# A change to a kernel

A Trainium2 kernel in raw Bass. Each change is traced through the code before it is run; then its result is given, and at the end why.

## The inputs

From the reference program:

~~~python
D_MODEL = 1024
BATCH = 1
SEQ = 512
DEPTH = 2
GRID_W = 64
CTX_LEN = 256
ROPE_BASE = 10000.0
ALPHA = (2 * DEPTH) ** 0.25
BETA = (8 * DEPTH) ** -0.25
N_EVEN = (DEPTH + 1) // 2
N_ODD = DEPTH // 2
Q_BLOCK = 128
EPS = 1e-5
NEG = -1e30
H_MLA = 8
MLA_NOPE = 64
MLA_ROPE = 32
MLA_V = 64
MLA_Q_LORA = 384
MLA_KV_LORA = 256
H_RET = 4
RET_DK = 128
RET_DV = 128
RET_CHUNK = 128
AB_IN = MLA_Q_LORA + MLA_KV_LORA + MLA_ROPE + 2 * H_RET * RET_DK + 2 * H_RET * RET_DV
AB_MIX = H_MLA * MLA_V + H_RET * RET_DV
H_M = 8
M_DK = 64
M_DV = 128
M_CHUNK = 64
CONV_W = 3
M_IN = 2 * H_M * M_DK + 2 * H_M * M_DV + 4 * H_M
M_MIX = H_M * M_DV
D_FF = -(-8 * D_MODEL // (3 * 256)) * 256
kernel_name = 'hybrid_mla_retention_mlstm_dit'
_drawn_inputs = setup_inputs
def setup_inputs(seed: int = 0) -> dict:
    key = jax.random.key(seed)
    ks = jax.random.split(key, 24)
    f32 = jnp.float32
    D = D_MODEL
    def nrm(k, shape, s):
        return s * jax.random.normal(k, shape, f32)
    ret_base = jnp.log1p(-(2.0 ** (-5.0 - jnp.arange(H_RET, dtype=f32))))
    f_lin = jnp.linspace(3.0, 6.0, H_M, dtype=f32)
    zeros_h = jnp.zeros((H_M,), f32)
    gate_base = jnp.stack([zeros_h, f_lin, zeros_h, f_lin])
    return {
        'x': nrm(ks[0], (BATCH, SEQ, D), 1.0),
        'c': nrm(ks[1], (BATCH, D), 1.0),
        'ctx': nrm(ks[2], (BATCH, CTX_LEN, D), 1.0),
        'c_ctx': nrm(ks[3], (D,), 1.0),
        'mod_w': nrm(ks[4], (DEPTH, D, 6 * D), 0.5 * D ** -0.5),
        'mod_b': nrm(ks[5], (DEPTH, 6 * D), 0.02),
        'ln_g': 1.0 + nrm(ks[6], (DEPTH, 2, D), 0.02),
        'ln_b': nrm(ks[7], (DEPTH, 2, D), 0.02),
        'ffn_w_in': nrm(ks[8], (DEPTH, D, 2 * D_FF), D ** -0.5),
        'ffn_w_out': nrm(ks[9], (DEPTH, D_FF, D), BETA * D_FF ** -0.5),
        'ab_w_in': nrm(ks[10], (N_EVEN, D, AB_IN), D ** -0.5),
        'mla_q_norm': 1.0 + nrm(ks[11], (N_EVEN, MLA_Q_LORA), 0.02),
        'mla_w_uq': nrm(ks[12], (N_EVEN, MLA_Q_LORA, H_MLA * (MLA_NOPE + MLA_ROPE)), MLA_Q_LORA ** -0.5),
        'mla_kv_norm': 1.0 + nrm(ks[13], (N_EVEN, MLA_KV_LORA), 0.02),
        'mla_w_ukv': nrm(ks[14], (N_EVEN, MLA_KV_LORA, H_MLA * (MLA_NOPE + MLA_V)), MLA_KV_LORA ** -0.5),
        'ret_log_decay': ret_base * (1.0 + nrm(ks[15], (N_EVEN, 2, H_RET), 0.05)),
        'ab_w_out': nrm(ks[16], (N_EVEN, AB_MIX, D), BETA * AB_MIX ** -0.5),
        'm_w_in': nrm(ks[17], (N_ODD, D, M_IN), D ** -0.5),
        'm_conv_w': nrm(ks[18], (N_ODD, CONV_W, 2 * H_M * M_DK), CONV_W ** -0.5),
        'm_conv_b': nrm(ks[19], (N_ODD, 2 * H_M * M_DK), 0.02),
        'm_gate_b': gate_base[None] + nrm(ks[20], (N_ODD, 4, H_M), 0.1),
        'm_norm_g': 1.0 + nrm(ks[21], (N_ODD, M_MIX), 0.02),
        'm_w_out': nrm(ks[22], (N_ODD, M_MIX, D), BETA * M_MIX ** -0.5),
    }
def setup_inputs(seed=0):
    import zlib
    import numpy as np
    out = dict(_drawn_inputs(seed))
    spreads = {}
    factors = {'ctx': 3.534,
     'c_ctx': 2.898,
     'mod_b': 4.931,
     'mla_q_norm': 8.0,
     'mla_w_uq': 8.0,
     'mla_kv_norm': 8.0,
     'mla_w_ukv': 3.29,
     'ret_log_decay': 3.245,
     'm_conv_b': 8.0,
     'm_norm_g': 8.0}
    for name, (base, spread) in spreads.items():
        noise = np.random.default_rng([zlib.crc32(name.encode()), seed]).standard_normal(out[name].shape)
        drawn = base * np.exp(spread * noise) if base else spread * noise
        out[name] = __import__('jax').numpy.asarray(drawn.astype(out[name].dtype))
    for name, factor in factors.items():
        out[name] = (out[name] * factor).astype(out[name].dtype)
    return out
~~~

## The kernel

This version passes the check below. Parts that the changes do not touch are left out, as marked.

~~~python
from contextlib import ExitStack
import numpy as np
import concourse.bass as bass
from concourse import mybir
F32 = mybir.dt.float32
F32R = mybir.dt.float32r
ALU = mybir.AluOpType
ACT = mybir.ActivationFunctionType
AX = mybir.AxisListType
P = 128
D = 1024
KD = D // P
LAT, CTX = 512, 256
T = LAT + CTX
TT = T // P
LT = LAT // P
GRID_W = 64
ROPE_BASE = 10000.0
DEPTH = 2
ALPHA = (2 * DEPTH) ** 0.25
EPS = 1e-5
# ... lines 22 to 26 left out
H_M, M_DK, M_DV = 8, 64, 128
# ... lines 28 to 41 left out
V_C, V_CC, V_LG, V_LB = 0, 8, 16, 48
V_QN, V_KVN, V_CW, V_CB, V_NG = 80, 83, 85, 109, 117
# ... lines 44 to 47 left out
K_ID, K_ONE, K_RR, K_RM = 0, 128, 256, 384
# ... lines 49 to 87 left out
def build(nc, x, c, ctx, c_ctx, mod_w, mod_b, ln_g, ln_b, ffn_w_in, ffn_w_out, ab_w_in, mla_q_norm, mla_w_uq,
# ... lines 89 to 91 left out
    def sb(name, shape, dt=F32, at=None):
        return (at or es).enter_context(nc.sbuf_tensor(name, shape, dt))
# ... lines 94 to 98 left out
    def sem(name):
        return es.enter_context(nc.semaphore(name))
    kc = sb("kc", [P, K_BASE])
    ident, ones = kc[:, K_ID:K_ID + P], kc[:, K_ONE:K_ONE + P]
    rot_ret, rot_mla = kc[:, K_RR:K_RR + P], kc[:, K_RM:K_RM + P]
    selx = under(("selx", [P, KD, T], F32R))
    xT = sb("xT", [P, KD, T])
    ring = sb("ring", [P, RING, UNIT])
    vcol = sb("vcol", [P, P])
# ... lines 108 to 112 left out
    again = sb("again", [P, 64])
    epsc = sb("epsc", [P, 1])
# ... lines 115 to 119 left out
    lnm, lnr, s1, s2 = (lnbuf[:, i, :] for i in range(4))
# ... lines 121 to 123 left out
    ph = phase()
# ... lines 125 to 148 left out
    ph = phase()
# ... lines 150 to 165 left out
    ph = phase()
# ... lines 167 to 198 left out
    ph = phase()
# ... lines 200 to 211 left out
    ph = phase()
# ... lines 213 to 225 left out
    ph = phase()
# ... lines 227 to 236 left out
    ph.close()
    def w_part(s, part):
        return wsplit[:, (s + 2) % RING, part, :]
# ... lines 240 to 250 stand in the diff
              ("out1", N_OUT), ("ffn1", N_FFN))
    NB = {}
    UB = {}
# ... lines 254 to 273 left out
    ZB = (0, KD + 3 * KD)
# ... lines 275 to 286 left out
    landed = [sem(f"landed{i}") for i in range(RING)]
    consts_in, tabs_in, x_in, wq_in, wkv_in, gate_in = (sem(s) for s in ("consts_in", "tabs_in", "x_in", "wq_in", "wkv_in", "gate_in"))
    unit_done = sem("unit_done")
    vec_T, vec_ev, scol_ok, xT_mm, xT_ev = (sem(s) for s in ("vec_T", "vec_ev", "scol_ok", "xT_mm", "xT_ev"))
    mod_row, mod_T = sem("mod_row"), sem("mod_T")
    mod_ev = sem("mod_ev")
    input_full, input_hi, input_lo, xa_done, gains_ok = (sem(s) for s in ("input_full", "input_hi", "input_lo", "xa_done", "gains_ok"))
    ln_sub, ln_subp = sem("ln_sub"), sem("ln_subp")
    ip_ev, sq_made, rms_mm, rms_ln, rms_ready, cq_norm = (sem(s) for s in ("ip_ev", "sq_made", "rms_mm", "rms_ln", "rms_ready", "cq_norm"))
    rope_mm, rope_ev, rope_done, rg_ready = (sem(s) for s in ("rope_mm", "rope_ev", "rope_done", "rg_ready"))
    strip_in, strip_exp = sem("strip_in"), sem("strip_exp")
    ret_s, ret_p, ret_o, ret_ev, ret_var, ret_rstd = (sem(s) for s in ("ret_s", "ret_p", "ret_o", "ret_ev", "ret_var", "ret_rstd"))
    mp_mm, mp_ev, mrope_mm, mrope_ev, mrope_done, qr_cp = (sem(s) for s in ("mp_mm", "mp_ev", "mrope_mm", "mrope_ev", "mrope_done", "qr_cp"))
    att_s, att_nmx, att_exp, att_t, att_tA, att_tB, att_o, att_n = (sem(s) for s in ("att_s", "att_nmx", "att_exp", "att_t", "att_tA", "att_tB", "att_o", "att_n"))
    oT_mm, oT_hi, oT_ev, z_ev = sem("oT_mm"), sem("oT_hi"), sem("oT_ev"), sem("z_ev")
    ln_sq, ln_sum1, ln_sum2, ln_mm, ln_mean, ln_var, ln_rstd, ln_norm, x_new = (sem(s) for s in ("ln_sq", "ln_sum1", "ln_sum2", "ln_mm", "ln_mean", "ln_var", "ln_rstd", "ln_norm", "x_new"))
    z_hi, z_lo, z_cols, late_gate = (sem(s) for s in ("z_hi", "z_lo", "z_cols", "late_gate"))
    hi_made, lo_made, ffn_tile, silu_done, h_done, uhi_done, ulo_done = (sem(s) for s in ("hi_made", "lo_made", "ffn_tile", "silu_done", "h_done", "uhi_done", "ulo_done"))
    kr_hi, qk_hi, qk_lo, att_r, att_p = (sem(s) for s in ("kr_hi", "qk_hi", "qk_lo", "att_r", "att_p"))
    gate_w, gate_mm, gate_ev, f_ev, conv_done, silu_ev, vg_ev, pad_ok = (sem(s) for s in ("gate_w", "gate_mm", "gate_ev", "f_ev", "conv_done", "silu_ev", "vg_ev", "pad_ok"))
    ls_in, ls_ln, rows_ok, floor_in, floor_ok, tr_mm, tr_ev = (sem(s) for s in ("ls_in", "ls_ln", "rows_ok", "floor_in", "floor_ok", "tr_mm", "tr_ev"))
    row_zero, nx_hi, nx_lo, wr_in, wr_exp, qr_in, qx_hi, qx_lo, sel_ok = (sem(s) for s in ("row_zero", "nx_hi", "nx_lo", "wr_in", "wr_exp", "qr_in", "qx_hi", "qx_lo", "sel_ok"))
    m_kt, m_kw, m_mb, mexp, msel, m_qb, m_q, m_s, m_p, m_u, m_st = (sem(s) for s in ("m_kt", "m_kw", "m_mb", "mexp", "msel", "m_qb", "m_q", "m_s", "m_p", "m_u", "m_st"))
# ... lines 310 to 316 stand in the diff
    RET_TILES = [(j, 0) for j in range(TT)] + [(j, 1) for j in range(LT, TT)]
    ATT_LAG = 3
    def paT_at(j, seg):
        return (j * LAT, LAT) if seg == 0 else (TT * LAT + (j - LT) * CTX, CTX)
# ... lines 321 to 331 left out
    M_SCALE, R_SCALE, A_SCALE = M_DK ** -0.5, RET_D ** -0.5, DQ ** -0.5
# ... lines 333 to 355 left out
    NORM_ENDS = (2, 4, 6, 8)
# ... lines 357 to 359 left out
    def _(sp):
        def unit(n, dst, src):
            sp.dma_start(dst, src).then_inc(landed[n % RING], 16)
        def slot_free(n):
            if n >= RING:
                direct, i = freed_by[n - RING]
                sp.wait_ge(unit_done if direct else lo_made, i + 1)
# ... lines 367 to 374 left out
        for f, c0 in enumerate(F_COLS):
# ... lines 376 to 380 left out
            if f == RING:
                sp.wait_ge(xT_mm, KD)
                sp.dma_start(cosR[:, :, :], consts[:, K_COSR:K_COSR + 2 * LAT].rearrange("p (a t) -> p a t", a=2)).then_inc(tabs_in, 16)
                sp.dma_start(cosM[:, :, :], consts[:, K_COSM:K_COSM + 2 * LAT].rearrange("p (a t) -> p a t", a=2)).then_inc(tabs_in, 16)
                sp.dma_start(rel[:, :], consts[:, K_REL:K_REL + REL_W]).then_inc(tabs_in, 16)
                sp.dma_start(lgc[:, 0, :], ret_log_decay[0].rearrange("a h -> (a h)").partition_broadcast(P)).then_inc(tabs_in, 16)
                w_q = mla_w_uq[0].rearrange("(k p) (h d) -> k p h d", p=P, h=H_MLA)
                for k in range(KQ):
                    for c0, a, b in ((Q_ROPE, NOPE, DQ), (Q_NOPE, 0, NOPE)):
                        dst = wuq[:, k, c0:c0 + H_MLA * (b - a)].rearrange("p (h d) -> p h d", h=H_MLA)
                        sp.dma_start(dst, w_q[k, :, :, a:b]).then_inc(wq_in, 16)
# ... lines 392 to 396 left out
        sp.wait_ge(unit_done, UB["in0"] + N_IN0)
        w_kv = mla_w_ukv[0].rearrange("(k p) (h d) -> k p h d", p=P, h=H_MLA)
        for k in range(KKV):
            for c0, a, b in ((KV_NOPE, 0, NOPE), (KV_V, NOPE, NOPE + MLA_V)):
                dst = wukv[:, k, c0:c0 + H_MLA * (b - a)].rearrange("p (h d) -> p h d", h=H_MLA)
                sp.dma_start(dst, w_kv[k, :, :, a:b]).then_inc(wkv_in, 16)
# ... lines 403 to 411 left out
        def ffn_units(l):
# ... lines 413 to 416 left out
            for third, (j0, nj) in enumerate(THIRDS):
                start = 0
                if third == 0:
# ... lines 420 to 425 left out
                with sp.Fori(start, nj // 2) as it:
                    for s in range(4):
                        sp.wait_ge(lo_made, it * 4 + (U + s - RING + 1))
# ... lines 429 to 431 left out
                with sp.Fori(0, 2) as it:
                    for s in range(4):
                        sp.wait_ge(lo_made, it * 4 + (U + s - RING + 1))
# ... lines 435 to 452 left out
        w_out = m_w_out[0].rearrange("(k p) n -> p k n", p=P)
        for m in range(KD):
            n = NB["out1"] + m
# ... lines 456 to 465 stand in the diff
        def loaded(n):
            pe.wait_ge(landed[n % RING], 16 * (n // RING + 1))
        pe.wait_ge(consts_in, 16 * 13)
        pe.transpose(half(0)[:, 0:96], brow[0:96, :], ident[0:96, 0:96])
        pe.transpose(half(1)[:, 0:V_ROWS], vrow[0:V_ROWS, :], ident[0:V_ROWS, 0:V_ROWS]).then_inc(vec_T, 1)
# ... lines 471 to 479 left out
        def mod_rows_stacked(l, g, bank, first=0, end=KD):
# ... lines 481 to 487 left out
        def mod_columns(l, g, pair):
            pe.wait_ge(mod_row, MOD_AT[l, g])
            for b in range(KD):
                mm = pe.transpose(pair[:, 2 * b:2 * b + 2], mrow[0:2, b * P:(b + 1) * P], ident[0:2, 0:2])
# ... lines 492 to 495 left out
        for k in range(KD):
# ... lines 497 to 499 left out
            for t in range(TT):
                mm = pe.transpose(PS[b][:, t * P:(t + 1) * P], xin[:, t, k * P:(k + 1) * P], ident)
# ... lines 502 to 573 left out
        def token_major(stage, i0, banks, wsp, h_hi, h_lo, ready):
            for q in range(4):
                i = i0 + q
                split_unit(stage, i)
                for k in (2 * q, 2 * q + 1):
                    w_hi, w_lo = (wsp[a][:, i % 2, 512 * (k % 2):512 * (k % 2) + 512] for a in range(2))
                    for t, b in banks:
                        if k == 0:
                            ready(b)
                        cols = slice(t * P, (t + 1) * P)
# ... lines 584 to 773 left out
        def ln_sums(i):
            l = i // 2
            for q, (src, ready, count) in enumerate(((s1, ln_sum1, i + 1), (s2, ln_sum2, KD * (i + 1)))):
                pe.wait_ge(ready, count)
                for a, b, _ in SEGS[l]:
                    mm = pe.matmul(ln_pairs(i)[q][:, a:b], ones, src[:, a:b], start=True, stop=True)
                mm.then_inc(ln_mm, 1)
        def ffn(l):
            U, J = FB[l], JB[l]
            z0 = ZB[l] + KD
            for third, (j0, nj) in enumerate(THIRDS):
# ... lines 785 to 792 left out
                if third == 0:
                    pe.wait_ge(z_cols, l + 1)
                    for s in range(4):
                        pe.wait_ge(lo_made, U + s + 1)
                        if s == 2:
                            pe.wait_ge(ln_mean, 2 * l + 1)
                        if s == 3:
                            pe.wait_ge(ln_var, 2 * l + 1)
# ... lines 801 to 824 left out
                with pe.Fori(0 if third else 2, nj // 2) as it:
                    for s in range(4):
                        if s % 2 == 0:
                            if third:
                                pe.wait_ge(z_ev, z0 + KD * third - 2 + s)
# ... lines 830 to 835 left out
                with pe.Fori(0, 2) as it:
                    for s in range(4):
                        if s < 2:
                            pe.wait_ge(h_done, J + nj - 1 + s + H_CREDIT)
                        pe.wait_ge(z_ev, it * 4 + (z0 + KD * third + s - 3))
# ... lines 841 to 900 left out
        for k in range(KD):
            split_unit("in1", 16 + k)
            for b in (4, 5, 6, 7, 0, 1, 2, 3):
                if k == 0:
                    pe.wait_ge(vg_ev, {2: 3, 3: 4, 0: 5, 1: 6}[b // 2])
                cols, c0 = slice((b // 2) * P, (b // 2 + 1) * P), 512 * (b % 2)
# ... lines 907 to 937 left out
        def m_scores(p):
            pe.wait_ge(mexp, 4 * p + 4)
            for c in range(LT):
                for b in range(2):
                    rows, cols = slice(M_DK * b, M_DK * (b + 1)), slice(c * P, (c + 1) * P)
# ... lines 943 to 957 left out
        def m_values(i):
# ... lines 959 to 965 left out
            cols = slice(c * P, (c + 1) * P)
# ... lines 967 to 969 left out
            for d in range(2):
                n = order_tile(d, c)
                for b in range(2):
                    rows = slice(M_DK * b, M_DK * (b + 1))
                    pe.matmul(dst(b, d), qs[rows, p % 2, d, cols], stt_[rows, p % 2, d, n, :], start=(d == 0), stop=False,
                              skip_group_check=True)
            for d in range(2):
                for b in range(2):
                    mm = pe.matmul(dst(b, d), pe_[:, p % 2, b, d, cols], mv[:, c, 2 * p + b, :], start=False, stop=True,
# ... lines 979 to 986 left out
        for p in range(1, NP + 1):
# ... lines 988 to 1002 left out
            if p == NP:
                for c in range(4):
                    if c % 2 == 0:
                        pe.wait_ge(mn_done, c // 2 + 1)
# ... lines 1007 to 1019 stand in the diff
        steps = 0
        def step(ins):
            nonlocal steps
            steps += 1
            ins.then_inc(act_step, 1)
            act.wait_ge(act_step, steps)
        rows = [(c[0], V_C, 8), (c_ctx, V_CC, 8), (ln_g.rearrange("l s n -> (l s n)"), V_LG, 32),
                (ln_b.rearrange("l s n -> (l s n)"), V_LB, 32), (mla_q_norm[0], V_QN, KQ), (mla_kv_norm[0], V_KVN, KKV),
                (m_conv_w[0].rearrange("w n -> (w n)"), V_CW, 24), (m_conv_b[0], V_CB, 8), (m_norm_g[0], V_NG, 8)]
        act.dma_start(kc[:, :], consts[:, 0:K_BASE]).then_inc(consts_in, 16)
        for src, at, nr in rows:
# ... lines 1031 to 1037 left out
        act.activation(scol[:, :], vcol[:, V_C:V_C + 16], ACT.Silu).then_inc(scol_ok, 1)
        def split_high(stage, i, w_hi, width=UNIT):
# ... lines 1040 to 1043 left out
            act.activation(w_hi[:, i % 2, :], ring[:, n % RING, :], ACT.Copy).then_inc(hi_made, 1)
        def next_input(i, hi, raw, scale, bias, ready, first, split=None):
            segs = ALL_SEGS if i < 3 else SEGS[1]
            split_after = {0: (0, 1), 2: (6, 7)}.get(i)
            for k in range(KD):
                act.wait_ge(ready, first + k + 1)
                for a, b, v in segs:
                    ins = act.activation(raw[:, k, a:b], xT[:, k, a:b], ACT.Identity, bias=bias(k, v), scale=scale(k, v))
                ins.then_inc(input_full, 1)
                act.wait_ge(input_full, KD * i + k + 1)
                act.activation(hi[:, k, 0:b], raw[:, k, 0:b], ACT.Copy).then_inc(input_hi, 1)
                if split_after is None:
                    split(k)
                elif k in split_after:
                    split(split_after.index(k))
# ... lines 1059 to 1062 left out
        def strips(h):
            b, lgf, lgb = h % 2, h, H_RET + h
            act.wait_ge(strip_in, 2 * h + 1)
            act.activation(strip[:, b, 0:REL_W], strip[:, b, 0:REL_W], ACT.Exp, scale=lgc[:, 0, lgf:lgf + 1])
            act.activation(strip[:, b, REL_W:], rel[:, 0:S2_W], ACT.Exp, scale=lgc[:, 0, lgf:lgf + 1], bias=lgc[:, 2, lgf:lgf + 1])
            act.activation(stripb, stripb, ACT.Exp, scale=lgc[:, 1, lgb:lgb + 1]).then_inc(strip_exp, 1)
        def strips_end(h):
            lgb = H_RET + h
            act.wait_ge(strip_in, 2 * h + 2)
            act.activation(stripb[:, 0:S2_W], rel[:, 0:S2_W], ACT.Exp, scale=lgc[:, 1, lgb:lgb + 1],
                           bias=lgc[:, 3, lgb:lgb + 1]).then_inc(strip_exp, 1)
        def inverse_rms(i, k):
            act.wait_ge(rms_mm, i + 1)
            act.activation(rms[:, i, :], PS[3][:, 0:T], ACT.Ln, scale=1.0 / (k * P), bias=epsc[:, :]).then_inc(rms_ln, 1)
            act.wait_ge(rms_ln, i + 1)
            act.activation(rms[:, i, :], rms[:, i, :], ACT.Exp, scale=-0.5).then_inc(rms_ready, 1)
        act.wait_ge(eps_ok, 1)
        for f in range(NF):
# ... lines 1081 to 1091 left out
            act.activation(dst, src, ACT.Copy).then_inc(ip_ev, 1)
# ... lines 1093 to 1101 left out
        for i in range(3):
            act.activation(rv[:, 2 * i:2 * i + 2, :], PS[i][:, :].rearrange("p (t d) -> p t d", t=2), ACT.Copy).then_inc(ip_ev, 1)
# ... lines 1104 to 1124 left out
        def att_high(h):
            ks_, qs_ = kss[h % 2], qss[h % 2]
            act.wait_ge(qr_cp, h + 1)
            if h < 2:
                act.activation(ks_[NOPE:DQ, 0, :], krope[NOPE:DQ, :], ACT.Copy).then_inc(kr_hi, 1)
# ... lines 1130 to 1132 left out
            act.activation(qs_[0:DQ, 0, :], qh[0:DQ, h, :], ACT.Copy).then_inc(qk_hi, 1)
        for m, (kind, i) in enumerate(MLA):
            if m == 3:
                act.wait_ge(ret_var, 1)
                step(act.activation(rrs[:, :], rmv[:, :, 1], ACT.Ln, bias=epsc[:, :]))
                act.activation(rrs[:, :], rrs[:, :], ACT.Exp, scale=-0.5).then_inc(ret_rstd, 1)
# ... lines 1139 to 1144 left out
            else:
                dst, scale = (qh, A_SCALE) if kind == "q_nope" else (kh, 1.0)
# ... lines 1147 to 1158 left out
        def att_copy(it):
# ... lines 1160 to 1164 left out
            act.activation(dst, PS[2][:, 0:LAT].rearrange("p (j q) -> p j q", q=P), ACT.Copy).then_inc(att_tA, 1)
# ... lines 1166 to 1172 left out
        def ln_square(i, m):
# ... lines 1174 to 1176 left out
            if KD * i + m >= 2:
                act.wait_ge(ln_sum2, KD * i + m - 1)
            act.activation(sq[:, m % 2, 0:NT[l]], xT[:, m, 0:NT[l]], ACT.Square).then_inc(ln_sq, 1)
        def layer_norm(i):
            l, nt = i // 2, NT[i // 2]
            act.activation(lnr[:, 0:1], epsc[:, :], ACT.Ln)
            act.wait_ge(ln_mm, 2 * i + 1)
            sums = ln_pairs(i)[0][:, 0:nt]
            act.activation(lnm[:, 0:nt], sums, ACT.Copy, scale=1.0 / D)
            act.activation(s1[:, 0:nt], sums, ACT.Square, scale=1.0 / D).then_inc(ln_mean, 1)
            act.wait_ge(ln_var, i + 1)
            step(act.activation(lnr[:, 0:nt], s2[:, 0:nt], ACT.Ln))
            act.activation(lnr[:, 0:nt], lnr[:, 0:nt], ACT.Exp, scale=-0.5).then_inc(ln_rstd, 1)
# ... lines 1190 to 1198 left out
        def ffn_split(l, u, s, width, n_of):
# ... lines 1200 to 1202 left out
            act.activation(w_part(s, 0)[:, 0:width], ring[:, (NB[f"ffn{l}"] + s) % RING, 0:width], ACT.Copy).then_inc(hi_made, 1)
# ... lines 1204 to 1232 left out
        def ffn(l):
# ... lines 1234 to 1238 left out
            def late_silu(j):
                act.wait_ge(late_gate, 2 * l + j + 1)
                for a, b, v in SEGS[l]:
                    ins = act.activation(sg[:, j, a:b], sg[:, j, a:b], ACT.Silu, bias=late_c[:, j, 1, 2 * v + 1:2 * v + 2])
                ins.then_inc(silu_done, 1)
            def late_u(j):
                act.wait_ge(h_done, JB[l] + j + 1 + H_CREDIT)
                act.activation(hidden(0, j)[0][:, 0:nt], hu[:, j, 0:nt], ACT.Copy).then_inc(uhi_done, 1)
# ... lines 1247 to 1257 left out
            for third, (j0, nj) in enumerate(THIRDS):
# ... lines 1259 to 1262 left out
                def high(it, jj):
# ... lines 1264 to 1266 left out
                    act.activation(dst, hu[:, jj, 0:nt], ACT.Copy).then_inc(uhi_done, 1)
                with act.Fori(0 if third else 1, nj // 2 - 1) as it:
# ... lines 1269 to 1282 left out
                for m in range(KD):
                    if m + 2 < KD:
                        split_static(V + m + 2, nj * P)
                    elif third < 2:
# ... lines 1287 to 1295 stand in the diff
        act.dma_start(wgr[:, :, :], m_w_in[0].rearrange("(k p) n -> p k n", p=P)[:, :, C_MG:C_MG + 4 * H_M]).then_inc(gate_in, 16)
        for g in range(4):
            act.dma_start(gb[32 * g:32 * g + H_M, :], m_gate_b[0, g].unsqueeze(1)).then_inc(gate_in, 16)
        act.dma_start(selr[0:NROW, :], consts[0:NROW, K_SEL:K_SEL + SEL_W]).then_inc(gate_in, 16)
# ... lines 1300 to 1303 left out
        for g, dst in enumerate((li, gt, li, gt)):
            act.activation(dst[0:H_M, g // 2, :], PS[3][32 * g:32 * g + H_M, 0:T], ACT.Identity,
                           bias=gb[32 * g:32 * g + H_M, :]).then_inc(gate_ev, 1)
        def conv_in(f):
# ... lines 1308 to 1314 left out
            ins = act.activation(cpad[:, f % 2, 1:1 + LAT], PS[f % 3][:, 0:LAT], ACT.Copy)
            if f >= 4:
                ins = act.activation(cpad[:, f % 2, LAT + 3:T + 3], PS[f % 3][:, LAT:T], ACT.Copy)
            ins.then_inc(f_ev, 1)
        def conv_out(f):
            act.wait_ge(conv_done, f + 1)
            bias = vcol[:, V_CB + f:V_CB + f + 1]
            if f < 4:
                act.activation(mq[:, f, :], cacc[:, f % 2, 0:LAT], ACT.Silu, bias=bias).then_inc(silu_ev, 1)
            else:
                act.activation(mk[:, f - 4, 0:LAT], cacc[:, f % 2, 0:LAT], ACT.Silu, bias=bias)
                act.activation(mk[:, f - 4, LAT:T], cacc[:, f % 2, LAT + 2:T + 2], ACT.Silu, bias=bias).then_inc(silu_ev, 1)
# ... lines 1327 to 1329 left out
        step(act.activation(lf[0:H_M, :, :], gbc[0:H_M, :, :], ACT.Exp))
        act.activation(lf[0:H_M, :, :], lf[0:H_M, :, :], ACT.Ln, bias=onec[0:H_M, :]).then_inc(ls_ln, 1)
# ... lines 1332 to 1338 left out
        act.activation(gbc[0:H_M, :, 0:LAT], gbc[0:H_M, :, 0:LAT], ACT.Exp, scale=-1.0).then_inc(floor_ok, 1)
# ... lines 1340 to 1344 left out
        step(act.activation(qr[0:H_M, :, :], qr[0:H_M, :, :], ACT.Exp))
        act.wait_ge(row_zero, 2)
        act.activation(qx[0:H_M, :, :], qr[0:H_M, :, :], ACT.Copy).then_inc(qx_hi, 1)
        act.wait_ge(rows_ok, 1)
        act.activation(nx[0:H_M, :, :], negm[0:H_M, :, :], ACT.Copy).then_inc(nx_hi, 1)
        act.activation(selx[0:NROW, 0:SEL_W // (T - LAT), LAT:T], selr[0:NROW, :].rearrange("p (k n) -> p k n", n=T - LAT),
                       ACT.Copy).then_inc(sel_ok, 1)
        pairs = ((0, 1, 2), (3, 0, 1))
        for g in range(2):
            for i in range(10 + 4 * g, 14 + 4 * g):
                split_high("in1", i, whi1)
            for i, b in enumerate(pairs[g]):
                for q in range(2):
                    ins = act.activation(mv[:, 2 * i + q, 4 * g:4 * g + 4, 0:M_DV],
                                         half(2 * b + q).rearrange("p (h d) -> p h d", h=4), ACT.Copy)
# ... lines 1360 to 1366 left out
        def m_inverse_std(i):
            act.wait_ge(mvar, i + 1)
            cols = slice(LT * NORM_ENDS[i - 1] if i else 0, LT * NORM_ENDS[i])
            step(act.activation(mrs[:, cols], mmv[:, cols, 1], ACT.Ln, bias=epsc[:, :]))
            act.activation(mrs[:, cols], mrs[:, cols], ACT.Exp, scale=-0.5).then_inc(mrstd, 1)
        def m_exps(p, b):
# ... lines 1373 to 1376 left out
            for d in range(2):
                for c in range(LT):
                    cols = slice(c * P, (c + 1) * P)
                    ins = act.activation(pe_[:, p % 2, b, d, cols], half(d)[:, cols], ACT.Exp, bias=acol[:, d, c, h:h + 1])
# ... lines 1381 to 1387 left out
            if p >= 2:
                m_inverse_std(p - 2)
            if p < NP:
                m_exps(p, 1)
# ... lines 1392 to 1405 stand in the diff
        def step(ins):
            nonlocal steps
            steps += 1
            ins.then_inc(dve_step, 1)
            dve.wait_ge(dve_step, steps)
# ... lines 1411 to 1413 left out
        dve.memset(epsc[:, :], EPS).then_inc(eps_ok, 1)
        dve.wait_ge(vec_T, 1)
        dve.tensor_copy(vcol[:, 0:V_ROWS], half(1)[:, 0:V_ROWS]).then_inc(vec_ev, 1)
        dve.tensor_copy(modb[:, :], half(0)[:, 0:96])
        for k in range(KD):
            dve.wait_ge(xT_mm, k + 1)
            dve.tensor_copy(xT[:, k, :], PS[1 + k % 2][:, 0:T]).then_inc(xT_ev, 1)
# ... lines 1421 to 1430 left out
        def mod_columns(l, g, pair):
# ... lines 1432 to 1434 left out
            for v in range(2):
                dst = modc[:, l, g, :, :].rearrange("p b v -> p v b")[:, v, :]
                if g in (1, 4):
                    ins = dve.scalar_tensor_tensor(dst, src[:, v, :], 1.0, modb[:, at:at + KD], ALU.add, ALU.add)
                else:
                    ins = dve.tensor_tensor(dst, src[:, v, :], modb[:, at:at + KD], ALU.add)
# ... lines 1441 to 1451 left out
        def gains(i):
            l, g0 = ((0, 3), (1, 0), (1, 3))[i]
            for v in range(2):
                sc, sh = modc[:, l, g0 + 1, :, v], modc[:, l, g0, :, v]
                dve.tensor_tensor(gain[:, i, 0, :, v], sc, vcol[:, V_LG + KD * i:V_LG + KD * (i + 1)], ALU.mult)
# ... lines 1457 to 1463 stand in the diff
        step(ins)
        for c in range(KQ + KKV):
            i = 0 if c < KQ else 1
            dve.wait_ge(rms_ready, i + 1)
            dve.scalar_tensor_tensor(cqkv[:, c, :], cqkv[:, c, :], vcol[:, V_QN + c:V_QN + c + 1], rms[:, i, :],
                                     ALU.mult, ALU.mult).then_inc(cq_norm, 1)
        def rope(r, bank, X, tab, tmp, lo, hi, mm, ev, done):
            dve.wait_ge(mm, r + 1)
            dve.tensor_tensor(tmp[lo:hi, :], bank[lo:hi, :], tab[lo:hi, 1, :], ALU.mult).then_inc(ev, 1)
            step(dve.tensor_tensor(X, X, tab[lo:hi, 0, :], ALU.mult))
            dve.tensor_tensor(X, X, tmp[lo:hi, :], ALU.add).then_inc(done, 1)
# ... lines 1475 to 1482 left out
        def strips_args(h):
# ... lines 1484 to 1486 left out
            dve.tensor_scalar(a, rel[:, :], -far, 0.0, ALU.add, ALU.max)
            dve.tensor_scalar(stripb, rel[:, :], -far, 0.0, ALU.add, ALU.min).then_inc(strip_in, 1)
        def strips_mask(h):
# ... lines 1490 to 1492 left out
            step(dve.scalar_tensor_tensor(stripb, rel[:, :], far, stripb, ALU.is_le, ALU.mult))
            dve.tensor_tensor(a, a, stripb, ALU.add).then_inc(strip_in, 1)
        def strips_sum(h):
            dve.wait_ge(strip_exp, 2 * h + 2)
            step(dve.tensor_tensor(strip[:, h % 2, REL_W:], strip[:, h % 2, REL_W:], stripb[:, 0:S2_W], ALU.add))
# ... lines 1498 to 1504 left out
        def ret_weigh(h):
            if h >= 2:
                dve.wait_ge(ret_o, h - 1)
            for i, (j, seg) in enumerate(RET_TILES):
# ... lines 1509 to 1575 left out
        def att_inverse(it):
            dve.wait_ge(att_exp, it + 1)
            dve.reciprocal(den[:, 1, it:it + 1], den[:, 0, it:it + 1]).then_inc(att_r, 1)
# ... lines 1579 to 1617 left out
        def ln_sum(i, m, z):
            nt = NT[i // 2]
            dve.wait_ge(z_ev, z)
            if m == 0:
                ins = dve.tensor_copy(s1[:, 0:nt], xT[:, m, 0:nt])
            else:
                ins = dve.tensor_tensor(s1[:, 0:nt], s1[:, 0:nt], xT[:, m, 0:nt], ALU.add)
            if m == KD - 1:
                ins.then_inc(ln_sum1, 1)
            else:
                step(ins)
        def layer_norm(i, parts=None, mod=None, mod2=None, between=None):
            nt = NT[i // 2]
            dve.wait_ge(ln_mm, 2 * i + 2)
            dve.wait_ge(ln_mean, i + 1)
            step(dve.scalar_tensor_tensor(s2[:, 0:nt], ln_pairs(i)[1][:, 0:nt], 1.0 / D, s1[:, 0:nt], ALU.mult, ALU.subtract))
            dve.tensor_scalar(s2[:, 0:nt], s2[:, 0:nt], 0.0, EPS, ALU.max, ALU.add).then_inc(ln_var, 1)
            def centre(k):
                dve.tensor_tensor(xT[:, k, 0:nt], xT[:, k, 0:nt], lnm[:, 0:nt], ALU.subtract).then_inc(ln_sub, 1)
            for k in range(LEAD):
                centre(k)
            dve.wait_ge(ln_rstd, i + 1)
            for k in range(KD):
                if k < SUB_DVE:
                    dve.wait_ge(ln_sub, SUB_DVE * i + k + 1)
                else:
                    dve.wait_ge(ln_subp, (KD - SUB_DVE) * i + k - SUB_DVE + 1)
                dve.tensor_tensor(xT[:, k, 0:nt], xT[:, k, 0:nt], lnr[:, 0:nt], ALU.mult).then_inc(ln_norm, 1)
                if k + LEAD < SUB_DVE:
                    centre(k + LEAD)
                if parts and k >= 2:
                    low_chunk(i + 1, k - 2, *parts)
                if between:
                    between(k)
                if mod and k == 2:
                    mod_rows(*mod, PS[2])
                if mod and k == 6:
                    mod_columns(*mod, PS[2])
            if parts:
                if mod2:
                    mod_rows(*mod2, PS[3])
                low_chunk(i + 1, KD - 2, *parts)
                if mod2:
                    mod_columns(*mod2, PS[3])
                low_chunk(i + 1, KD - 1, *parts)
# ... lines 1663 to 1668 left out
        def late_tile(l, j, g, dst):
            nt, nc_ = NT[l], 2 * (2 - l)
            step(dve.tensor_copy(late_c[:, j, g, 0:nc_], PS[2 * j + g][:, LATE_COL[l]:LATE_COL[l] + nc_]))
            for a, b, at, v in LATE_TOKENS[l]:
                ins = dve.scalar_tensor_tensor(dst[:, a:b], lnm[:, a:b], late_c[:, j, g, 2 * v:2 * v + 1],
                                               PS[2 * j + g][:, at:at + b - a], ALU.mult, ALU.add)
            step(ins)
            return dve.tensor_tensor(dst[:, 0:nt], dst[:, 0:nt], lnr[:, 0:nt], ALU.mult)
# ... lines 1677 to 1679 left out
        def late_values(l, j):
            dve.wait_ge(uhi_done, JB[l] + j - 1 + U_CREDIT)
            step(late_tile(l, j, 0, hu[:, j, :]))
        def late_product(l, j):
            dve.wait_ge(silu_done, JB[l] + j + 1)
            for a, b, v in SEGS[l]:
                ins = dve.scalar_tensor_tensor(hu[:, j, a:b], hu[:, j, a:b], late_c[:, j, 0, 2 * v + 1:2 * v + 2], sg[:, j, a:b],
                                               ALU.add, ALU.mult)
# ... lines 1688 to 1692 left out
        def out_projection(l, in_lo):
            nt = NT[l]
            for c in range(KD):
# ... lines 1696 to 1699 left out
                else:
                    ins = dve.scalar_tensor_tensor(in_lo[:, c, 0:nt], oT_bank(l, c)[:, 0:nt], vcol[:, V_NG + c:V_NG + c + 1], hi,
                                                   ALU.mult, ALU.subtract)
                ins.then_inc(oT_ev, 1)
            for v in range(2 - l):
                g_at, b_at = NT[l] + 2 * v, NT[l] + 2 * v + 1
                g_, b_ = gain[:, 2 * l, 0, :, v], gain[:, 2 * l, 1, :, v]
                step(dve.tensor_scalar(zhi[:, :, g_at], g_, -1.0, None, ALU.mult))
                step(dve.tensor_copy(zhi[:, :, b_at], b_))
# ... lines 1709 to 1711 left out
            for m in range(KD):
# ... lines 1713 to 1715 left out
                if m >= 1:
                    late_low(l, m - 1)
                    ln_sum(2 * l, m - 1, ZB[l] + m)
            late_low(l, KD - 1)
            ln_sum(2 * l, KD - 1, ZB[l] + KD)
            parts = {3: late_gates, 4: late_values, 5: late_product, 7: late_rest}
# ... lines 1722 to 1727 stand in the diff
            for third, (j0, nj) in enumerate(THIRDS):
                with dve.Fori(0 if third else 1, nj // 2) as it:
                    for jj in range(2):
                        dve.wait_ge(silu_done, it * 2 + (J + jj + 1))
# ... lines 1732 to 1734 left out
                        j = it * 2 + jj
                        hi = uhi[:, bass.ds(j, 1), 0:nt].rearrange("p a t -> p (a t)")
                        lo = ulo[:, bass.ds(j, 1), 0:nt].rearrange("p a t -> p (a t)")
# ... lines 1738 to 1758 stand in the diff
        z_, g_, b_ = gt[0:H_M, :, :], gbc[0:H_M, :, :], lf[0:H_M, :, :]
        dve.scalar_tensor_tensor(g_, z_, -1.0, z_, ALU.mult, ALU.min).then_inc(ls_in, 1)
        def conv(f):
# ... lines 1762 to 1766 left out
            def tap(i):
                return vcol[:, V_CW + 8 * i + f:V_CW + 8 * i + f + 1]
            step(dve.tensor_scalar(y, cpad[:, f % 2, 1:1 + w], tap(1), None, ALU.mult))
            step(dve.scalar_tensor_tensor(y, cpad[:, f % 2, 0:w], tap(0), y, ALU.mult, ALU.add))
            dve.scalar_tensor_tensor(y, cpad[:, f % 2, 2:2 + w], tap(2), y, ALU.mult, ALU.add).then_inc(conv_done, 1)
        dve.wait_ge(ls_ln, 1)
        step(dve.scalar_tensor_tensor(b_, z_, 0.0, b_, ALU.min, ALU.subtract))
        def scan(dst, src, d, op, init):
            for a, b in ((LAT, T), (0, LAT)):
                sl = slice(a, b) if d == 0 else slice(b - 1, a - 1 if a else None, -1)
                step(dve.tensor_tensor_scan(dst[0:H_M, d, sl], src[0:H_M, d, sl], src[0:H_M, d, sl], init, op, ALU.bypass))
# ... lines 1778 to 1780 left out
        for d in range(2):
            scan(gbc, lf, d, ALU.add, 0.0)
        conv(1)
        step(dve.tensor_tensor(li[0:H_M, :, :], li[0:H_M, :, :], g_, ALU.subtract))
# ... lines 1785 to 1788 left out
        dve.tensor_tensor(gbc[0:H_M, :, 0:LAT], gbc[0:H_M, :, 0:LAT], gt[0:H_M, :, 0:LAT], ALU.add).then_inc(floor_in, 1)
# ... lines 1790 to 1793 left out
        later = slice(P, LAT), slice(0, LAT - P)
        first = slice(0, P), slice(LAT - P, LAT)
        sent = slice(0, LAT - P), slice(P, LAT)
        unsent = slice(LAT - P, LAT), slice(0, P)
# ... lines 1798 to 1891 left out
        for p in range(1, NP + 1):
# ... lines 1893 to 1896 left out
            if p >= 2:
                step(m_stats(i - 1))
# ... lines 1899 to 1911 left out
        step(m_stats(LT * NP - 1))
# ... lines 1913 to 1919 left out
        step(ins)
        cols = slice((H_M - 2) * M_DV, H_M * M_DV)
        dve.wait_ge(mn_done, NP - 1)
        dve.tensor_tensor(mo[:, :, cols], mo[:, :, cols], hb[:, :, cols], ALU.mult).then_inc(mn_done, 1)
# ... lines 1924 to 1932 stand in the diff
            pool.wait_ge(input_full, k + 1)
            pool.tensor_scalar(xT[:, k, 0:T], xT[:, k, 0:T], ALPHA, None, ALU.mult).then_inc(xa_done, 1)
        def residual_chunk(i, k):
            nt = NT[(i + 1) // 2]
            pool.wait_ge(input_full, KD * (i + 1) + k + 1)
            pool.tensor_scalar(xT[:, k, 0:nt], xT[:, k, 0:nt], again[:, KD * i + k:KD * i + k + 1],
                               again[:, 32 + KD * i + k:32 + KD * i + k + 1], ALU.mult, ALU.add).then_inc(xa_done, 1)
        def layer_norm(i):
            nt = NT[i // 2]
            pool.wait_ge(ln_mean, i + 1)
            for k in range(SUB_DVE, KD):
                pool.tensor_tensor(xT[:, k, 0:nt], xT[:, k, 0:nt], lnm[:, 0:nt], ALU.subtract).then_inc(ln_subp, 1)
# ... lines 1945 to 1953 left out
        def out_projection(l, wsp):
            split_low(f"out{l}", 0, wsp[:, 0], wsp[:, 1])
            split_low(f"out{l}", 1, wsp[:, 0], wsp[:, 1])
            for m in range(KD):
# ... lines 1958 to 1961 left out
                ln_sum(2 * l, m)
            for v in (2, 3):
                ffn_low(l, FB[l] + v + 1, v, UNIT)
            layer_norm(2 * l)
        def ln_sum(i, m):
            nt = NT[i // 2]
            pool.wait_ge(ln_sq, KD * i + m + 1)
            if m == 0:
                pool.tensor_copy(s2[:, 0:nt], sq[:, 0, 0:nt]).then_inc(ln_sum2, 1)
            else:
                pool.wait_ge(ln_sum2, KD * i + m)
                pool.tensor_tensor(s2[:, 0:nt], s2[:, 0:nt], sq[:, m % 2, 0:nt], ALU.add).then_inc(ln_sum2, 1)
        def ffn(l):
# ... lines 1975 to 1987 left out
            low(FB[l] + full + 1, 0, w)
            low(FB[l] + full + 2, 1, w)
            for m in range(KD):
# ... lines 1991 to 1997 stand in the diff
                scale_chunk(i - 2)
        pool.wait_ge(xa_done, KD)
        for i in range(N_ATT):
            pool.wait_ge(att_r, i + 1)
# ... lines 2002 to 2039 left out
        def m_normalise(p):
# ... lines 2041 to 2048 left out
            cols = slice(2 * p * M_DV, (2 * p + 2) * M_DV)
            pool.tensor_tensor(mo[:, :, cols], mo[:, :, cols], hb[:, :, cols], ALU.mult).then_inc(mn_done, 1)
        m_select(0, 0)
        m_select(0, 1)
        for p in range(1, NP + 1):
            i = LT * (p - 1)
            if p < NP:
                m_select(p, 0)
            if p < NP:
                m_select(p, 1)
            if p >= 2:
# ... lines 2060 to 2065 stand in the diff
        'm_gate_b', 'm_norm_g', 'm_w_out']
def kernel(**inputs):
    import concourse.bacc as _bacc
    from concourse.bass_utils import run_bass_kernel_spmd as _run
# ... lines 2070 to 2078 left out
    args.append(nc.dram_tensor("out", (1, LAT, D), F32, kind="ExternalOutput").ap())
# ... lines 2080 to 2082 left out
~~~

## The check

Each version is built for the chip and then run in the instruction-level simulator with its race detector on. The run must end, and the outputs must be finite and agree with the reference within bounds. A version can fail by a data race, a semaphore race, a deadlock, NaN or inf, wrong values, a read of memory that it has not written, or a refusal by the build. The simulator fills memory that was never written with NaN and refuses most reads of bytes that still belong to an earlier tile.

## Change 1, to the kernel above

~~~diff
--- before.py
+++ after.py
@@ -240,11 +240,21 @@
     def hidden(third, j):
         return (u0[:, 0, :], u0[:, 1, :]) if third == 0 and j == 0 else (uhi[:, j, :], ulo[:, j, :])
     ph = phase()
+    zfin = sb("zfin", [P, KD, LAT], at=ph)
+    mgf = sb("mgf", [P, 2, LAT], at=ph)
+    bfin = sb("bfin", [P, D], at=ph)
     orow = sb("orow", [P, LT, D], at=ph)
+    fs = lnr[:, 0:40]
+    FIN_POOL = (KD - 2, KD - 1)
+    FIN_ORDER = (0, 1, 2, 3, 6, 4, 7, 5)
+    FIN_ACT, FIN_DVE = ((0, 0), (1, 0), (3, 1)), ((2, 0), (3, 0), (0, 1), (1, 1), (2, 1))
+    FIN_OUT = (("d", 2, 0), ("p", 0, 0), ("d", 3, 0), ("d", 0, 1), ("p", 1, 0), ("d", 1, 1), ("d", 2, 1), ("p", 3, 1))
     ph.close()
     PS = [es.enter_context(nc.psum_tensor(f"ps{i}", [P, 1024], F32)) for i in range(4)]
     def half(i):
         return PS[i // 2][:, 512 * (i % 2):512 * (i % 2) + 512]
+    def fin_bank(t, q):
+        return half(2 * t + 1 - q)
     N_IN0, N_OUT, N_FFN, N_IN1 = 22, KD, sum(2 * nj + KD for _, nj in THIRDS), 24
     STAGES = (("mod00", KD), ("mod01", KD), ("in0", N_IN0), ("mod03", KD), ("mod04", KD), ("mod02", KD), ("mod10", KD),
               ("mod11", KD), ("mod05", KD), ("mod14", KD), ("mod15", KD), ("out0", N_OUT), ("ffn0", N_FFN), ("mod12", KD), ("mod13", KD), ("in1", N_IN1),
@@ -310,7 +320,8 @@
     m_o, m_num, mvar, mrstd, mn_done = (sem(s) for s in ("m_o", "m_num", "mvar", "mrstd", "mn_done"))
     eps_ok, ones_ok = sem("eps_ok"), sem("ones_ok")
     out_mm, out_st = sem("out_mm"), sem("out_st")
-    out_ev = [sem("out_ev_even"), sem("out_ev_odd")]
+    b_in, zg_made, mg_made, zc_dve, zc_pool, fin_rstd = (sem(s) for s in ("b_in", "zg_made", "mg_made", "zc_dve", "zc_pool", "fin_rstd"))
+    fin_scaled, fin_pool, fin_dve = sem("fin_scaled"), sem("fin_pool"), sem("fin_dve")
     dve_step, act_step, pool_step = sem("dve_step"), sem("act_step"), sem("pool_step")
     F_COLS = [0, P, 2 * P, 3 * P, 4 * P, C_KR] + [C_RQ + P * i for i in range(4)] + [C_RK + P * i for i in range(4)]
     NF = len(F_COLS)
@@ -456,10 +467,13 @@
             slot_free(n)
             unit(n, view(n % RING, KD), w_out[:, :, m * P:(m + 1) * P])
         ffn_units(1)
-        for t in range(LT):
-            sp.wait_ge(out_ev[t % 2], t // 2 + 1)
-            sp.dma_start(out[0, t * P:(t + 1) * P, :], orow[:, t, :]).then_inc(out_st, 16)
-        sp.wait_ge(out_st, 16 * LT)
+        made = {"d": 0, "p": 0}
+        for by, t, q in FIN_OUT:
+            made[by] += 1
+            sp.wait_ge(fin_dve if by == "d" else fin_pool, made[by])
+            cols = slice(512 * q, 512 * (q + 1))
+            sp.dma_start(out[0, t * P:(t + 1) * P, cols], orow[:, t, cols]).then_inc(out_st, 16)
+        sp.wait_ge(out_st, 16 * len(FIN_OUT))
     @block.tensor
     def _(pe):
         pe.sem_inc(ffn_tile, TILE_CREDIT)
@@ -1007,13 +1021,27 @@
                     turn_chunk(1, c, m_source)
         out_projection(1, m_source, hlo_out1, wsp_out1)
         ffn(1)
-        ln_sums(3)
-        pe.wait_ge(ln_rstd, 4)
-        for k in range(KD):
-            pe.wait_ge(x_new, k + 1)
+        pe.wait_ge(ln_sum1, 4)
+        for b in (0, 4):
+            pe.matmul(half(b), ones, s1[:, 0:LAT], start=True, stop=True).then_inc(ln_mm, 1)
+        for t in range(LT):
+            pe.matmul(half(2)[:, t:t + 1], s1[:, t * P:(t + 1) * P], ones[:, 0:1], start=True, stop=True)
+        pe.wait_ge(ln_sum2, KD * 4)
+        for t in range(LT):
+            mm = pe.matmul(half(2)[:, LT + t:LT + t + 1], s2[:, t * P:(t + 1) * P], ones[:, 0:1], start=True, stop=True)
+        mm.then_inc(ln_mm, 1)
+        for k in FIN_ORDER:
+            if k in FIN_POOL:
+                pe.wait_ge(zc_pool, FIN_POOL.index(k) + 1)
+            else:
+                pe.wait_ge(zc_dve, k + 1)
+            if k == FIN_ORDER[4]:
+                pe.wait_ge(ln_var, 4)
+                pe.wait_ge(ln_mean, 4)
+                pe.wait_ge(zc_dve, 4)
             for t in range(LT):
-                mm = pe.transpose(PS[t][:, k * P:(k + 1) * P], xT[:, k, t * P:(t + 1) * P], ident)
-                if k == KD - 1:
+                mm = pe.transpose(fin_bank(t, k // 4)[:, (k % 4) * P:(k % 4 + 1) * P], zfin[:, k, t * P:(t + 1) * P], ident)
+                if k in (FIN_ORDER[3], FIN_ORDER[7]):
                     mm.then_inc(out_mm, 1)
     @block.scalar
     def _(act):
@@ -1287,9 +1315,17 @@
                         split_static(V + m + 2, UNIT)
                     if third == 2:
                         ln_square(2 * l + 1, m)
+                    if third == 2 and l == 1:
+                        if m == 0:
+                            act.dma_start(bfin[:, :], ln_b[1, 1].partition_broadcast(P)).then_inc(b_in, 16)
+                        if m == KD - 2:
+                            act.activation(fs[:, 32:33], epsc[:, :], ACT.Sqrt)
+                        g = V_LG + KD * 3 + m
+                        act.activation(zfin[:, m, :], xT[:, m, 0:LAT], ACT.Copy, scale=vcol[:, g:g + 1]).then_inc(zg_made, 1)
                 V += KD
                 J += nj
-            layer_norm(2 * l + 1)
+            if l == 0:
+                layer_norm(1)
         out_projection(0, wsp_out0[:, 0])
         ffn(0)
         act.wait_ge(lo_made, SB["in1"])
@@ -1392,14 +1428,16 @@
         m_inverse_std(NP - 1)
         out_projection(1, wsp_out1[:, 0])
         ffn(1)
-        for k in range(KD):
-            act.wait_ge(ln_norm, KD * 3 + k + 1)
-            g, b = V_LG + KD * 3 + k, V_LB + KD * 3 + k
-            act.activation(xT[:, k, 0:LAT], xT[:, k, 0:LAT], ACT.Identity, bias=vcol[:, b:b + 1],
-                           scale=vcol[:, g:g + 1]).then_inc(x_new, 1)
-        for t in (0, 2):
-            act.wait_ge(out_mm, t + 1)
-            act.activation(orow[:, t, :], PS[t][:, :], ACT.Copy).then_inc(out_ev[t % 2], 1)
+        act.wait_ge(ln_mm, 8)
+        for i, k in enumerate(FIN_POOL):
+            act.activation(mgf[:, i, :], half(4), ACT.Copy, scale=again[:, KD * 3 + k:KD * 3 + k + 1]).then_inc(mg_made, 1)
+        act.activation(lnm[:, 0:LAT], half(4), ACT.Copy).then_inc(ln_mean, 1)
+        act.wait_ge(ln_var, 4)
+        act.activation(fs[:, 16:20], fs[:, 12:16], ACT.Sqrt).then_inc(ln_rstd, 1)
+        act.wait_ge(fin_rstd, 1)
+        for t, q in FIN_ACT:
+            act.wait_ge(out_mm, LT * q + t + 1)
+            act.activation(orow[:, t, 512 * q:512 * (q + 1)], fin_bank(t, q), ACT.Copy, scale=fs[:, 20 + t:21 + t]).then_inc(fin_scaled, 1)
     @block.vector
     def _(dve):
         steps = 0
@@ -1457,7 +1495,9 @@
                 step(dve.tensor_tensor(gain[:, i, 1, :, v], sc, vcol[:, V_LB + KD * i:V_LB + KD * (i + 1)], ALU.mult))
                 ins = dve.tensor_tensor(gain[:, i, 1, :, v], gain[:, i, 1, :, v], sh, ALU.add)
             ins.then_inc(gains_ok, 1)
-        dve.tensor_scalar(again[:, :], vcol[:, V_LG:V_LG + 64], ALPHA, None, ALU.mult)
+        dve.tensor_scalar(again[:, 0:KD * 3], vcol[:, V_LG:V_LG + KD * 3], ALPHA, None, ALU.mult)
+        dve.tensor_scalar(again[:, KD * 3:KD * 4], vcol[:, V_LG + KD * 3:V_LG + KD * 4], -1.0 / D, None, ALU.mult)
+        dve.tensor_scalar(again[:, 32:64], vcol[:, V_LB:V_LB + 32], ALPHA, None, ALU.mult)
         dve.wait_ge(tabs_in, 16 * 4)
         for i, f in ((1, -1.0), (2, float(P)), (3, 640.0)):
             ins = dve.tensor_scalar(lgc[:, i, :], lgc[:, 0, :], f, None, ALU.mult)
@@ -1722,6 +1762,31 @@
             layer_norm(2 * l, (hhi, hlo, hlo_raw), between=lambda k: parts[k](l, 0) if k in parts else None)
             for part in (late_gates, late_values, late_product, late_rest):
                 part(l, 1)
+        def final_norm():
+            dve.wait_ge(ln_mm, 7)
+            for k in range(FIN_POOL[0]):
+                dve.wait_ge(zg_made, k + 1)
+                if k == 4:
+                    dve.wait_ge(ln_mean, 4)
+                sums = half(0) if k < 4 else lnm[:, 0:LAT]
+                dve.scalar_tensor_tensor(zfin[:, k, :], sums, again[:, KD * 3 + k:KD * 3 + k + 1], zfin[:, k, :],
+                                         ALU.mult, ALU.add).then_inc(zc_dve, 1)
+                if k == 2:
+                    dve.wait_ge(ln_mm, 9)
+                    step(dve.tensor_copy(fs[:, 0:8], half(2)[:, 0:2 * LT]))
+                    step(dve.scalar_tensor_tensor(fs[:, 8:12], fs[:, 0:4], -1.0 / (D * D), fs[:, 0:4], ALU.mult, ALU.mult))
+                    step(dve.scalar_tensor_tensor(fs[:, 12:16], fs[:, 4:8], 1.0 / D, fs[:, 8:12], ALU.mult, ALU.add))
+                    dve.tensor_scalar(fs[:, 12:16], fs[:, 12:16], 0.0, EPS, ALU.max, ALU.add).then_inc(ln_var, 1)
+                if k == 3:
+                    dve.wait_ge(ln_rstd, 4)
+                    dve.reciprocal(fs[:, 20:24], fs[:, 16:20]).then_inc(fin_rstd, 1)
+            dve.wait_ge(fin_rstd, 1)
+            dve.wait_ge(b_in, 16)
+            for t, q in FIN_DVE:
+                dve.wait_ge(out_mm, LT * q + t + 1)
+                cols = slice(512 * q, 512 * (q + 1))
+                dve.scalar_tensor_tensor(orow[:, t, cols], fin_bank(t, q), fs[:, 20 + t:21 + t], bfin[:, cols],
+                                         ALU.mult, ALU.add).then_inc(fin_dve, 1)
         def ffn(l):
             nt = NT[l]
             V, J, z0 = 0, JB[l], ZB[l] + KD
@@ -1738,21 +1803,21 @@
                         dve.tensor_tensor(lo, hu[:, jj, 0:nt], hi.bitcast(F32), ALU.subtract).then_inc(ulo_done, 1)
                 V += 2 * nj
                 for m in range(KD):
+                    if third == 2 and m >= 1:
+                        ln_sum(2 * l + 1, m - 1, z0 + 2 * KD + m)
                     dve.wait_ge(ffn_tile, FT[l] + V + m + 1 + TILE_CREDIT)
                     if third == 0:
                         dve.wait_ge(xa_done, KD * (2 * l + 1) + m + 1)
                     else:
                         dve.wait_ge(z_ev, z0 + KD * (third - 1) + m + 1)
                     z_update(l, 5, m, PS[m % 4])
-                    if third == 2 and m >= 1:
-                        ln_sum(2 * l + 1, m - 1, z0 + 2 * KD + m)
                 V += KD
                 J += nj
             ln_sum(2 * l + 1, KD - 1, z0 + 3 * KD)
             if l == 0:
                 layer_norm(1, (hT1, hlo1, hlo1_raw), (1, 2), (1, 3))
             else:
-                layer_norm(3)
+                final_norm()
         out_projection(0, hx[:, 1])
         ffn(0)
         dve.wait_ge(gate_ev, 4)
@@ -1924,9 +1989,6 @@
         gains(2)
         out_projection(1, hlo_out1)
         ffn(1)
-        for t in (1, 3):
-            dve.wait_ge(out_mm, t + 1)
-            dve.tensor_copy(orow[:, t, :], PS[t][:, :]).then_inc(out_ev[t % 2], 1)
     @block.gpsimd
     def _(pool):
         def scale_chunk(k):
@@ -1991,7 +2053,8 @@
                 if m + 2 < KD:
                     low(FB[l] + full + m + 3, (m + 2) % 4, w)
                 ln_sum(2 * l + 1, m)
-            layer_norm(2 * l + 1)
+            if l == 0:
+                layer_norm(1)
         for i in range(N_IN0):
             split_low("in0", i, wsp_in0[:, 0], wsp_in0[:, 1])
             if 2 <= i < 2 + KD:
@@ -2060,6 +2123,15 @@
                 m_normalise(p - 2)
         out_projection(1, wsp_out1)
         ffn(1)
+        for i, k in enumerate(FIN_POOL):
+            pool.wait_ge(zg_made, k + 1)
+            pool.wait_ge(mg_made, i + 1)
+            pool.tensor_tensor(zfin[:, k, :], zfin[:, k, :], mgf[:, i, :], ALU.add).then_inc(zc_pool, 1)
+        pool.wait_ge(b_in, 16)
+        for i, (t, q) in enumerate(FIN_ACT):
+            pool.wait_ge(fin_scaled, i + 1)
+            cols = slice(512 * q, 512 * (q + 1))
+            pool.tensor_tensor(orow[:, t, cols], orow[:, t, cols], bfin[:, cols], ALU.add).then_inc(fin_pool, 1)
     es.close()
 _INS = ['x', 'c', 'ctx', 'c_ctx', 'mod_w', 'mod_b', 'ln_g', 'ln_b', 'ffn_w_in', 'ffn_w_out', 'ab_w_in', 'mla_q_norm',
         'mla_w_uq', 'mla_kv_norm', 'mla_w_ukv', 'ret_log_decay', 'ab_w_out', 'm_w_in', 'm_conv_w', 'm_conv_b',
~~~

### Trace

**Step 1. Hunks in order.**
- Allocation: `zfin`, `mgf`, `bfin` precede `orow` in the last phase; `fs` is a view of `lnr[:, 0:40]`; the `FIN_*` tables and `fin_bank(t, q) = half(2t+1-q)` are added.
- Semaphores: `out_ev` goes; `b_in`, `zg_made`, `mg_made`, `zc_dve`, `zc_pool`, `fin_rstd`, `fin_scaled`, `fin_pool`, `fin_dve` come.
- SP: eight half-row stores in `FIN_OUT` order.
- PE: `ln_sums(3)` is replaced by sums into `half(0)`, `half(4)` and columns of `half(2)`, then transposes of `zfin`.
- ACT: scaled copies into `zfin` in third 2 of `ffn(1)`, the `bfin` load, a Sqrt warm-up; a new tail.
- DVE: `again` is split; `final_norm` is new; `ln_sum` moves ahead of `z_update`.
- Pool: chunks 6 and 7, and the bias add for ACT's three tiles.

**Step 2. `ln_mm` counts.** Three calls of `ln_sums` give 6. The loop `for b in (0, 4)` makes 7 and 8, and the final `mm.then_inc(ln_mm, 1)` makes 9. DVE waits 7 for `half(0)` and 9 for `half(2)`; ACT waits 8 for `half(4)`. Each wait names the matmul that fills its bank. The Trainium skill (TensorE page) says matmuls complete in program order, so 9 also covers the s1 columns.

**Step 3. Are those banks free when PE writes them?** `z_update(l, 5, m, PS[m % 4])` reads the first halves, up to m=7 on PS[3]. PE waits `ln_sum1 >= 4`, raised after `ln_sum(3, 7)`, which waits for `z_ev` of the last update. All updates are finished by then. The odd halves, if used at all, held up-projection tiles consumed before `h_done`, and the down tiles follow that.

**Step 4. Column sums.** `lhsT = s1[:, t*P:(t+1)*P]` is 128×128 and `ones[:, 0:1]` is 128×1, so the output is [128, 1] per token block. Each has `start=True`, which clears bits in the bank but not data, as the PSUM page of the Trainium skill states. Nothing accumulates there, so columns 0..7 all survive.

**Step 5. Statistics.** `fs[0:4]` is the sum, `fs[4:8]` the sum of squares. `fs[8:12] = (sum * -1/D²) * sum = -mean²`. `fs[12:16] = sq/D - mean²`, clamped, plus EPS. Each read of a just-written DVE result follows a `step`. ACT waits `ln_var >= 4` (three earlier norms gave 3), writes `fs[16:20]`, raises `ln_rstd` to 4; DVE waits 4, takes the reciprocal and raises `fin_rstd`. The waits match producers.

**Step 6. Is `lnr` still in use when ACT writes `fs[:, 32:33]`?** The last readers are the `lnr` multiplies of `layer_norm(2)` and `late_tile` on DVE, in third 0. The write sits at third 2, m=6, behind `ln_square`, whose chain goes through later DVE `z_ev` updates. The wait itself is in left-out lines 1174 to 1176, but even the printed `ln_sum2` wait follows. DVE's own old reads of `lnr[:, 0:24]` are earlier on its queue, and its waits on `z_ev`, raised by its later updates, cover them.

**Step 7. `again`.** Columns 0..23 keep ALPHA·gamma, 24..31 become -gamma/D, 32..63 keep ALPHA·beta since V_LB is V_LG+32. `residual_chunk(i, k)` needs columns 24..31 only for i=3; its printed input index `KD * (i + 1)` and `gain` for three inputs give i up to 2. Pool's old columns are unchanged in value.

**Step 8. Centring.** ACT writes `zfin[:, m, :] = gamma * x`; `zg_made` climbs 1..8. DVE at k=0 waits 1 and adds `sums * (-gamma/D)`, so zfin = gamma(x - mean). For k=4 and 5 it reads `lnm`, after `ln_mean >= 4`. Pool does 6 and 7: `zg_made >= 7` and `mg_made >= 1`, then 8 and 2. ACT's copy into `lnm` overwrites data last read in the early part of `ffn(1)`. A `[P,1]` scale is legal for an ACTIVATE, and Pool touches SBUF only.

**Step 9. Can the tail deadlock?** DVE stops at k=2 for `ln_mm` 9, which needs `ln_sum2 >= 32`: Pool's chain fed by `ln_square`, with no dependence on `final_norm`. DVE stops at k=3 for `ln_rstd` 4: ACT goes `ln_mm` 8, mgf twice, lnm, then `ln_var` 4, which DVE raised at k=2. PE waits `zc_dve` 1, 2, 3, 4, then for k=6 `zc_pool` 1, then `zc_dve` 5, `zc_pool` 2, `zc_dve` 6. None of these needs `out_mm`. The order closes.

**Step 10. Transposes over the sum banks.** k=0..3 write `half(1,3,5,7)`. k=6 is the first into `half(0,2,4,6)`, behind `ln_var >= 4` (half(2) copied), `ln_mean >= 4` (ACT's third and last read of half(4)), `zc_dve >= 4` (last read of half(0)). DVE k=4 and k=5 use `lnm`, not PSUM. While ACT or DVE drain q=0 from odd halves, PE writes even ones: separate banks.

**Step 11. `out_mm` and stores.** k=3 gives 1..4; k=5, last in order, gives 5..8. Consumers wait `LT * q + t + 1`; for (3, 1) that is 8, right. FIN_ACT and FIN_DVE together name all eight pairs once. FIN_OUT's "d" entries run (2,0),(3,0),(0,1),(1,1),(2,1) and its "p" entries (0,0),(1,0),(3,1), the same orders as the producers. `out_st` ends at 128.

**Step 12. Bias.** `ln_b[1, 1].partition_broadcast(P)` fills `bfin`; DVE and Pool both wait `b_in >= 16`. Pool adds in place after `fin_scaled`. ACT's scale `fs[:, 20+t]` waits `fin_rstd`.

**Step 13. Moved `ln_sum`.** At m it waits `z0 + 2*KD + m`, the count after `z_update(m-1)`. DVE has already issued that, for l=0 as well, so no cycle arises.

**Step 14. Does the phase memory collide?** `zfin` (16 KiB), `mgf` (4), `bfin` (4) open the phase at 0..24 KiB, `orow` ends at 40. `zfin` and `bfin` are written while down-projection operands live. What the FFN phase has at those offsets is left out. A `zhi` of 8×772 words would be 24,704 bytes, covering 24,576, and be dead by third 2's down tiles; that placement is not visible. `orow` is written only after `out_mm`, when PE has consumed every FFN operand. No printed line shows an overlap with live bytes.

**Step 15. Weighing.** Counts, banks, arithmetic and waits all hold. The riskiest new access is the early `zfin`/`bfin` write in a shared phase, ordered after up-projection through `z_ev`; its aliasing stays unseen. Next is the transpose into `half(0)`, `half(2)` and `half(4)`, closed by the three waits at `FIN_ORDER[4]`. The forecast is that the version passes.

Verdict before the run: it passes the check (chance of passing: 79 in 100).

### Result

The version passed the check. It also gave the right result on a Trainium2 chip.

## Why change 1 passed

A near version failed with a data race:

~~~text
PsumBankConflict: PSUM bank conflict (core 0): DVE READ(ps0) and the earlier Activation READ(ps0) both use PSUM bank 0, partitions 0-31, and nothing orders them: the earlier instruction is Activation instruction #798 and engine DVE is only synchronized with Activation instructions through #788.
Prior Instruction I-10351 : ACT Activation out=[dt.float32@lnbuf_set:[[4608, 128], [1, 512]]] in=[dt.float32@ps0_set:[[1024, 128], [1, 512]], 0, 1, 0] func=ActivationFunctionType.Copy  update:S[ln_mean]++1
[cut]
~~~

From that version to this one:

~~~diff
--- before.py
+++ after.py
@@ -1023,5 +1023,6 @@
         ffn(1)
         pe.wait_ge(ln_sum1, 4)
-        pe.matmul(half(0), ones, s1[:, 0:LAT], start=True, stop=True).then_inc(ln_mm, 1)
+        for b in (0, 4):
+            pe.matmul(half(b), ones, s1[:, 0:LAT], start=True, stop=True).then_inc(ln_mm, 1)
         for t in range(LT):
             pe.matmul(half(2)[:, t:t + 1], s1[:, t * P:(t + 1) * P], ones[:, 0:1], start=True, stop=True)
@@ -1428,8 +1429,8 @@
         out_projection(1, wsp_out1[:, 0])
         ffn(1)
-        act.wait_ge(ln_mm, 7)
+        act.wait_ge(ln_mm, 8)
         for i, k in enumerate(FIN_POOL):
-            act.activation(mgf[:, i, :], half(0), ACT.Copy, scale=again[:, KD * 3 + k:KD * 3 + k + 1]).then_inc(mg_made, 1)
-        act.activation(lnm[:, 0:LAT], half(0), ACT.Copy).then_inc(ln_mean, 1)
+            act.activation(mgf[:, i, :], half(4), ACT.Copy, scale=again[:, KD * 3 + k:KD * 3 + k + 1]).then_inc(mg_made, 1)
+        act.activation(lnm[:, 0:LAT], half(4), ACT.Copy).then_inc(ln_mean, 1)
         act.wait_ge(ln_var, 4)
         act.activation(fs[:, 16:20], fs[:, 12:16], ACT.Sqrt).then_inc(ln_rstd, 1)
@@ -1772,5 +1773,5 @@
                                          ALU.mult, ALU.add).then_inc(zc_dve, 1)
                 if k == 2:
-                    dve.wait_ge(ln_mm, 8)
+                    dve.wait_ge(ln_mm, 9)
                     step(dve.tensor_copy(fs[:, 0:8], half(2)[:, 0:2 * LT]))
                     step(dve.scalar_tensor_tensor(fs[:, 8:12], fs[:, 0:4], -1.0 / (D * D), fs[:, 0:4], ALU.mult, ALU.mult))
~~~

The easiest place to break was the PSUM bank holding the sum of `s1`. Two engines need that sum at once: DVE reads `half(0)` for chunks 0 to 3 in `final_norm`, while ACT makes three reads for the two `mgf` copies and `lnm`. Nothing orders those DVE reads against ACT's reads, since DVE meets `dve.wait_ge(ln_mean, 4)` only at k == 4.

The near version let both read `half(0)`. The message names the pair: a DVE READ(ps0) and the Activation Copy that updates `ln_mean`, both in PSUM bank 0. The rule comes from the PSUM skill page as well as the message: two engines on one bank and quadrant at once collide, two reads included.

Here `for b in (0, 4):` writes the sum twice. ACT waits for `ln_mm` 8 and reads `half(4)`; DVE waits for 7 and reads `half(0)`, then for 9 before `half(2)`. The simultaneous readers use different banks. The later transposes into these banks wait behind `ln_var` 4, `ln_mean` 4 and `zc_dve` 4. The version also gave the right result on the chip.

The trace in hindsight. The forecast was right. Steps 2 and 10 carry it: separate fills with `ln_mm` 7, 8 and 9, and the three waits before k=6. The trace followed who reads each bank, but did not ask whether DVE's and ACT's reads of the sum could meet in one bank, which is why the sum is computed twice.

Step 3 finds the banks free through the `ln_sum1` wait, resting for the odd halves on "if used at all", a guess. Step 6 rested partly on left-out lines, and step 14 on an unseen phase layout with a supposed `zhi` size; the pass shows that the checker found no fault there. No step's recounted numbers proved false.

To carry over. When a change lets two engines read one PSUM result, check that their reads are ordered or sit in different banks, since unordered reads of one bank and quadrant can collide too.
